# A change to a kernel

A Trainium2 kernel in raw Bass. Each change is traced through the code before it is run; then its result is given, and at the end why.

## The inputs

From the reference program:

~~~python
D_MODEL = 1024
BATCH = 1
SEQ = 256
DEPTH = 1
HEAD_DIM = 64
A_HEADS = 4
B_HEADS = 4
C_HEADS = 8
C_KV_HEADS = 2
A_W = A_HEADS * HEAD_DIM
B_W = B_HEADS * HEAD_DIM
C_QW = C_HEADS * HEAD_DIM
C_KVW = C_KV_HEADS * HEAD_DIM
N_BRANCH = 3
IN_SIZES = (A_W, A_W, A_W, B_W, B_W, B_W, B_HEADS, C_QW, C_KVW, C_KVW, D_MODEL, D_MODEL, D_MODEL)
IN_COLS = sum(IN_SIZES)
MOBA_BLOCK = 256
MOBA_TOPK = 3
Q_BLOCK = 128
WINDOW = 128
NUM_BUCKETS = 32
MAX_DISTANCE = 4096
D_FF = 2816
CONV_WIDTH = 3
EPS = 1e-6
NEG = -1e30
SCALE = HEAD_DIM ** -0.5
MEM_LEN = 256
D_MIX = D_MODEL
D_RWKV = D_MIX // 2
D_CONV = D_MIX - D_RWKV
RWKV_HEAD = 64
RWKV_HEADS = D_RWKV // RWKV_HEAD
CONV_WIDTH_2 = 31
DECAY_LORA = 64
AAA_LORA = 64
MV_LORA = 32
GATE_LORA = 128
XA_HEADS = 4
XA_HEAD_DIM = D_MODEL // XA_HEADS
D_FF_2 = -(-8 * D_MODEL // (3 * 256)) * 256
RMS_EPS = 1e-6
LN_EPS = 1e-5
GN_EPS = 64e-5
DECAY_SCALE = math.exp(-0.5)
N_RWKV_COLS = 3 * D_RWKV + DECAY_LORA + AAA_LORA + GATE_LORA
def setup_inputs(seed=0):
    out = dict(first_inputs(seed))
    for name, value in second_inputs(seed + 1).items():
        if name != "x":
            out[name + "_2"] = value
    return out
def setup_inputs(seed=0):
    import zlib
    import numpy as np
    out = dict(_drawn_inputs(seed))
    spreads = {}
    factors = {'sinks': 3.041, 'conv_b': 2.691, 'conv_ln_b_2': 4.463, 'k_k_2': 7.708, 'lnx_b_2': 5.841}
    for name, (base, spread) in spreads.items():
        noise = np.random.default_rng([zlib.crc32(name.encode()), seed]).standard_normal(out[name].shape)
        drawn = base * np.exp(spread * noise) if base else spread * noise
        out[name] = __import__('jax').numpy.asarray(drawn.astype(out[name].dtype))
    for name, factor in factors.items():
        out[name] = (out[name] * factor).astype(out[name].dtype)
    return out
~~~

## The kernel

This version passes the check below. Parts that the changes do not touch are left out, as marked.

~~~python
import math
from contextlib import ExitStack
import numpy as np
import concourse.bass as bass
from concourse import mybir
F32 = mybir.dt.float32
F32R = mybir.dt.float32r
ALU = mybir.AluOpType
ACT = mybir.ActivationFunctionType
AX = mybir.AxisListType
P = 128
T = 256
TT = T // P
D = 1024
KD = D // P
HD = 64
D_FF = 2816
FT = D_FF // P
PAIRS = FT // 2
# ... lines 20 to 24 left out
CHUNK = 64
CHUNKS = T // CHUNK
TAPS = 31
# ... lines 28 to 33 left out
MEM_A, MEM_B, MEM_C = 2, 5, 1
# ... lines 35 to 38 left out
FIRST_SLAB, _n = {}, 0
for _name, _count in STAGE_SLABS:
    FIRST_SLAB[_name] = _n
# ... lines 42 to 46 left out
FIRST_UNIT, _n = {}, 0
for _name, _count in STAGE_UNITS:
    FIRST_UNIT[_name] = _n
    _n += _count
UNIT_SIGNAL, _others = {}, 0
for _name, _count in STAGE_UNITS:
    for _i in range(_count):
# ... lines 54 to 59 left out
        if _slab is None:
            _others += 1
# ... lines 62 to 68 stand in the diff
for _name, _count in VEC_PARTS:
    VEC[_name] = _n
    _n += _count
# ... lines 72 to 77 stand in the diff
LEVELS = 6
# ... lines 79 to 93 stand in the diff
    MASKS[_name] = (_n, _count)
# ... lines 95 to 104 left out
MEM_DONE, _n = {}, 0
# ... lines 106 to 108 left out
def gate_place(i):
    stage = "gates_" + "abc"[i // 4]
    return FIRST_SLAB[stage] + i % 4, FIRST_UNIT[stage] + i % 4
def mem_place(i):
    stage, j = ("mem_a", i) if i < MEM_A else ("mem_b", i - MEM_A) if i < MEM_A + MEM_B else ("mem_c", i - MEM_A - MEM_B)
    return FIRST_SLAB[stage] + j, FIRST_UNIT[stage] + j + (stage == "mem_b" and j >= 2)
# ... lines 115 to 121 stand in the diff
    "dve_step",
# ... lines 123 to 134 left out
    "gc_ready", "gsq_ready", "gvar_ready", "grs_ready", "ginv_ready", "gb_ready", "gain_ready", "y_final",
# ... lines 136 to 143 stand in the diff
    def do(self, instruction):
        instruction.then_inc(self.semaphore, 1)
        self.count += 1
    def settle(self):
        if self.turn is None:
            self.engine.wait_ge(self.semaphore, self.count)
        else:
            self.engine.wait_ge(self.semaphore, self.turn * self.per_turn + self.count)
def build(nc, x_in, mem_in, weights, fb_w, pairs_vec, vec_in, rows_in, masks_in, late_in, onehot_in, table_in,
          row_small, lora_in, bias_scratch, out):
    with ExitStack() as ctx:
        def sb(name, shape, dt=F32, where=ctx):
            return where.enter_context(nc.sbuf_tensor(name, shape, dt))
        sems = {name: ctx.enter_context(nc.semaphore(name)) for name in SEMAPHORES}
        raw_in = [ctx.enter_context(nc.semaphore(f"raw_in_{s}")) for s in range(RAW)]
        out_freed = [sems["out_freed_0"], sems["out_freed_1"]]
        ps = ctx.enter_context(nc.psum_tensor("ps", [P, 8, 512], F32))
# ... lines 161 to 164 left out
        xn = sb("xn", [P, TT, D])
        shared = ExitStack()
        hT_hi = sb("hT_hi", [P, KD, T], F32R, shared)
        hT_lo = sb("hT_lo", [P, KD, T], F32R, shared)
        shared.close()
        tok = sb("tok", [P, 3, TT, 512])
# ... lines 171 to 176 stand in the diff
        stat = sb("stat", [P, 64])
# ... lines 178 to 202 left out
        hTm_hi = sb("hTm_hi", [P, KD, T], F32R)
        hTm_lo = sb("hTm_lo", [P, KD, T], F32R)
        feed = ExitStack()
# ... lines 206 to 212 stand in the diff
        glu = sb("glu", [P, 4, TAPS - 1 + T], F32, rwkv)
# ... lines 214 to 258 left out
        def bank(b):
            return ps[:, b, :]
        def banks(b, count):
            return ps[:, b:b + count, :].rearrange("p a n -> p (a n)")
        ident, ones_head, ones_all = m("ident"), m("ones_head"), m("ones_all")
        block = ctx.enter_context(nc.Block())
# ... lines 265 to 276 stand in the diff
                for s in range(RAW):
                    sp.wait_ge(sems["lo_ready"], turn * RAW + (s + 1))
                    src = weights[bass.ds(turn * RAW + (RAW + s), 1)].rearrange("a p n -> (a p) n")
                    sp.dma_start(raw[:, s, :], src).then_inc(raw_in[s], 16)
            for n in range((turns + 1) * RAW, SLABS):
# ... lines 282 to 301 stand in the diff
            pool.wait_ge(sems["bias_rows_out"], 32)
            for first, width in ((0, 2 * P), (2 * P, P)):
                src = bass.AP(bias_scratch.tensor, 0, [[1, P], [BIAS_ROW, 12], [1, width]])
                pool.dma_start(bias[:, :, first:first + width], src).then_inc(sems["bias_in"], 16)
            pool.wait_ge(sems["cum_row_ready"], 1)
            pool.dma_start(bias_scratch[12:16, 0:T], forget[:, 3, :]).then_inc(sems["cum_row_out"], 16)
# ... lines 308 to 321 stand in the diff
                                        taps.unsqueeze(2).broadcast_to([P, TAPS, 32]), ALU.mult)\
                    .then_inc(sems["taps_ready"], 1)
            pool.wait_ge(sems["x_ready"], X_READY["ln_f"] + TT)
# ... lines 325 to 337 stand in the diff
                    act.wait_ge(sems["slab_used"], n - SPLIT + 1 + SLABS_PER_TURN * turn)
                A(w_hi[:, n % SPLIT, :], raw[:, n % RAW, :], ACT.Copy).then_inc(sems["hi_ready"], 1)
            def splits(last):
# ... lines 341 to 353 stand in the diff
                    A(stat[:, 4 * q + TT + t:4 * q + TT + t + 1], stat[:, 4 * q + t:4 * q + t + 1], ACT.Sqrt,
# ... lines 355 to 367 stand in the diff
                return bank(u % 2)
            def evacuated(u, instruction):
# ... lines 370 to 380 stand in the diff
            act.wait_ge(sems["bias_ps_ready"], 1)
            A(bias_row[0:4, 0, :], ps[0:4, 6, 0:BIAS_ROW], ACT.Copy).then_inc(sems["bias_row_ready"], 1)
            A(bias_row[0:8, 1, :], ps[0:8, 7, 0:BIAS_ROW], ACT.Copy).then_inc(sems["bias_row_ready"], 1)
            n0, u0 = FIRST_SLAB["qkv"], FIRST_UNIT["qkv"]
# ... lines 385 to 412 left out
            def outputs(g):
                for o in (2 * g, 2 * g + 1):
                    act.wait_ge(sems["pv_ready"], o + 1)
                    A(oT_hi[:, o, :], ps[:, 6 + o % 2, 0:T], ACT.Copy).then_inc(sems["oT_hi_ready"], 1)
# ... lines 417 to 419 left out
            splits(n0 + 4)
# ... lines 421 to 426 stand in the diff
                for i in range(3 * g + 3, 3 * g + 6):
# ... lines 428 to 449 left out
                A(hT_hi[:, k, :], mg[:, k, :], ACT.Copy).then_inc(sems["hT_hi_ready"], 1)
# ... lines 451 to 453 left out
            sumsq("ln2", lambda t: x[:, t, :], x_tile("w_o"))
# ... lines 455 to 459 left out
            def up_pair(p, turn=0):
# ... lines 461 to 464 left out
                        act.wait_ge(sems["g_lo_ready"], p - 1 + 2 * turn)
# ... lines 466 to 474 left out
                A(ub[:, p % 2, 0, :, :], ub[:, p % 2, 0, :, :], ACT.Silu).then_inc(sems["silu_ready"], 1)
# ... lines 476 to 483 left out
            n_d, n_a = FIRST_SLAB["down"], FIRST_SLAB["mem_a"]
            splits(n_d + 3)
# ... lines 486 to 493 stand in the diff
                    dst, src = kmT[:, 2 * i:2 * i + 2, :].rearrange("p a n -> p (a n)"), unit(u)
# ... lines 495 to 507 stand in the diff
                for c, (dst, mu) in enumerate(tiles):
                    A(dst, src[:, c * T:(c + 1) * T], ACT.Copy, scale=omu[:, mu:mu + 1])\
                        .then_inc(sems["shift_base"], 1)
            def conv_out():
                act.wait_ge(sems["conv_mm"], 1)
                for i in range(4):
                    A(partial[:, i, :], bank(4 + i), ACT.Copy).then_inc(sems["conv_evac"], 1)
# ... lines 515 to 549 left out
                    A(rwide("P"), rwide("P"), ACT.Exp, scale=-DECAY_SCALE).then_inc(sems["decay_ready"], 1)
# ... lines 551 to 603 left out
                A(hT_hi[:, t, :], cacc[:, t, :], ACT.Copy).then_inc(sems["hT_hi_ready"], 1)
# ... lines 605 to 610 left out
            def acc_tile(name):
                return lambda t: (act.wait_ge(sems["acc_ready"], ACCS[name] + 1) if t == 0 else
                                  act.wait_ge(sems["slab_used"], ACC_END[name]))
            memory_until("gc")
            for t in range(4):
                act.wait_ge(sems["y_final"], t // 2 + 1)
                A(hT_hi[:, 4 + t, :], rt("kk", t), ACT.Copy).then_inc(sems["hT_hi_ready"], 1)
            splits(FIRST_SLAB["out2"] + 3)
# ... lines 619 to 627 stand in the diff
                splits(n0 + i + 1)
                evacuated(u0 + i, A(q2T[:, 2 * i:2 * i + 2, :].rearrange("p a n -> p (a n)"), unit(u0 + i), ACT.Copy,
                                    scale=(D // 4) ** -0.5))
            def cross_exps(h):
                act.wait_ge(sems["xnegmax"], h + 1)
                for qt in range(TT):
                    col = 2 * h + qt
                    A(xs[:, h, qt, :], ps[:, 2 + h % 2, qt * T:(qt + 1) * T], ACT.Exp, bias=cst[:, 8 + col:9 + col],
                      accum_out=cst[:, 16 + col:17 + col]).then_inc(sems["xprobs"], 1)
# ... lines 637 to 640 left out
                        .then_inc(sems["hT_hi_ready"], 1)
# ... lines 642 to 654 left out
            sumsq("y3", lambda t: banks(4 + 2 * t, 2), acc_tile("wo2"))
            sumsq("g4", lambda t: x[:, t, :], x_tile("y3"))
# ... lines 657 to 662 left out
                    act.wait_ge(sems["g_lo_ready"], PAIRS + p - 1 + 2 * turn)
# ... lines 664 to 679 left out
            sumsq("y5", lambda t: banks(4 + 2 * t, 2), acc_tile("down2"))
        @block.vector
        def _(dve):
            V = nc.vector
            step = Steps(dve, sems["dve_step"])
# ... lines 685 to 689 left out
            def splits(last):
                while next_slab[0] <= min(last, SLABS - 1):
                    split(next_slab[0])
                    next_slab[0] += 1
            def do(instruction):
                step.do(instruction)
            def settle():
                step.settle()
# ... lines 698 to 705 left out
            def inverse_rms(name, t):
                q = STATS[name]
                rms = stat[:, 4 * q + TT + t:4 * q + TT + t + 1]
                dve.wait_ge(sems["rms_ready"], TT * q + t + 1)
# ... lines 710 to 738 stand in the diff
                .then_inc(sems["fb_split"], 1)
            n0 = FIRST_SLAB["qkv"]
# ... lines 741 to 794 left out
            dve.wait_ge(sems["bias_in"], 32)
# ... lines 796 to 801 left out
            V.tensor_tensor_scan(out=forget[:, 3, :], data0=m("ones_all")[0:4, 0:1].broadcast_to([4, T]), data1=forget[:, 2, :],
                                 initial=0.0, op0=ALU.mult, op1=ALU.add).then_inc(sems["cum_row_ready"], 1)
# ... lines 804 to 875 left out
                        dve.wait_ge(sems["acc_ready"], ACCS[name] + 1)
                    else:
                        dve.wait_ge(sems["slab_used"], ACC_END[name])
                    V.tensor_tensor(x[:, t, :], x[:, t, :], banks(4 + 2 * t, 2), ALU.add).then_inc(sems["x_ready"], 1)
# ... lines 880 to 887 left out
                    .then_inc(sems["g_lo_ready"], 1)
# ... lines 889 to 923 left out
            next_slab[0] = FIRST_SLAB["down"] + 2
# ... lines 925 to 944 stand in the diff
# ... lines 945 to 990 left out
                        do(V.tensor_tensor_scan(out=rt("P", t), data0=m("scan"), data1=rt("w", t), initial=0.0,
                                                op0=ALU.mult, op1=ALU.add))
# ... lines 993 to 1012 left out
                    do(V.tensor_copy(pc[:, :, :], r4("P")[:, :, CHUNK - 1:T:CHUNK]))
# ... lines 1014 to 1155 left out
            for half in range(2):
                span = slice(half * 512, half * 512 + 512)
                dve.wait_ge(sems["gb_ready"], half + 1)
# ... lines 1159 to 1164 left out
            for t in range(4):
# ... lines 1166 to 1180 stand in the diff
            splits(FIRST_SLAB["wo2"])
# ... lines 1182 to 1188 left out
            def cross_low(h):
                dve.wait_ge(sems["hT_hi_ready"], KD * FILL["xa"] + 2 * h + 2)
# ... lines 1191 to 1193 left out
            for h in range(4):
# ... lines 1195 to 1202 left out
                if h >= 1:
# ... lines 1204 to 1210 stand in the diff
                n, u = FIRST_SLAB["gu2"] + 2 * p, FIRST_UNIT["gu2"] + 2 * p
# ... lines 1212 to 1222 left out
                gu_pair(2, turn)
# ... lines 1224 to 1230 stand in the diff
            def slab(n, turn=0):
                pe.wait_ge(sems["lo_ready"], n + 1 + SLABS_PER_TURN * turn)
                return w_hi[:, n % SPLIT, :], w_lo[:, n % SPLIT, :]
            def used(instruction):
                instruction.then_inc(sems["slab_used"], 1)
            def bank_free(u, turn=0):
                if u >= 2:
                    pe.wait_ge(out_freed[u % 2], u // 2 + 2 * turn)
            def operand(fill, k):
                pe.wait_ge(sems["hT_lo_ready"], KD * fill + k + 1)
            def three(dst, left, right, first, last):
                mm(dst, left[0], right[0], start=first, stop=False)
                mm(dst, left[0], right[1], start=False, stop=False)
                return mm(dst, left[1], right[0], start=False, stop=last)
            def features(n, u, fill, turn=0, tiles=2, between=None):
                bank_free(u, turn)
                hi, lo = slab(n, turn)
                for c in range(tiles):
                    if c and between:
                        between()
                    for k in range(KD):
                        if fill is not None and c == 0:
                            operand(fill, k)
                        w = slice(k * T + c * P, k * T + (c + 1) * P)
                        last = three(ps[:, u % 2, c * T:(c + 1) * T], (hi[:, w], lo[:, w]),
                                     (hT_hi[:, k, :], hT_lo[:, k, :]), k == 0, k == KD - 1)
# ... lines 1257 to 1273 stand in the diff
                    hi, lo = slab(n0 + i)
                    ready(i)
                    for t in range(TT):
# ... lines 1277 to 1285 left out
                        elif i == count - 1:
                            last.then_inc(sems["acc_ready"], 1)
            def token_narrow(n, u, first, width, between=None):
                hi, lo = slab(n)
                at = 0 if width == T else T
                for t in range(TT):
                    if t and between:
                        between()
                    for k in range(KD):
                        w = slice(k * T + first, k * T + first + width)
                        last = three(ps[:, u % 2, at + t * width:at + (t + 1) * width],
                                     [part[:, k, t * P:(t + 1) * P] for part in (hT_hi, hT_lo)],
# ... lines 1298 to 1304 stand in the diff
                .then_inc(sems["bias_ps_ready"], 1)
            n0, u0 = FIRST_SLAB["qkv"], FIRST_UNIT["qkv"]
            def qkv_slab(i, between=None):
                if i in (2, 5):
                    bank_free(u0 + i)
                    used(token_narrow(n0 + i, u0 + i, 0, T, between))
# ... lines 1311 to 1318 stand in the diff
                for k in range(KD):
                    w = slice(4 * k, 4 * k + 4)
                    last = three(ps[0:4, 6, 0:T], (fbw_hi[:, w], fbw_lo[:, w]), (hT_hi[:, k, :], hT_lo[:, k, :]),
# ... lines 1322 to 1327 stand in the diff
                    last = mm(ps[:, 2, 4 * t:4 * t + 4], forget[:, 3, t * P:(t + 1) * P], ident[0:4, 0:4], start=True,
# ... lines 1329 to 1335 left out
                    qtile, ktile = {"A": (pair, 2 + pair), "B": (4 + pair, 6 + pair), "C": (8 + 2 * (g - 2) + pair, 12)}[kind]
# ... lines 1337 to 1418 left out
            pe.wait_ge(sems["oT_lo_ready"], 8)
# ... lines 1420 to 1440 stand in the diff
                bank_free(u)
                hi, lo = slab(n)
                for c in range(2):
                    for k in range(KD):
                        part = slice(c * P, (c + 1) * P)
                        if i < 4:
                            w = slice(k * T + c * P, k * T + (c + 1) * P)
                            left, right = (hi[:, w], lo[:, w]), (hTm_hi[:, k, :], hTm_lo[:, k, :])
                        else:
                            w = slice(k * T, (k + 1) * T)
                            left, right = (hTm_hi[:, k, part], hTm_lo[:, k, part]), (hi[:, w], lo[:, w])
                        last = three(ps[:, u % 2, c * T:(c + 1) * T], left, right, k == 0, k == KD - 1)
                        if c == 1 and k == KD - 1:
                            used(last)
# ... lines 1455 to 1464 stand in the diff
                for i, (rows, j) in enumerate(((slice(0, 64), 0), (slice(64, 128), 0), (slice(0, 128), 1))):
# ... lines 1466 to 1505 left out
                last.then_inc(sems["conv_sum"], 1)
# ... lines 1507 to 1513 stand in the diff
                    pe.wait_ge(sems["kksq_ready"], 1)
# ... lines 1515 to 1669 left out
            def out_ready(i):
                if i == 1:
                    pe.wait_ge(sems["ginv_ready"], 1)
# ... lines 1673 to 1685 stand in the diff
# ... lines 1686 to 1713 left out
            for h in range(4):
# ... lines 1715 to 1717 left out
# ... lines 1718 to 1725 stand in the diff
    same = j // CHUNK == i // CHUNK
    parts = {"ident": j == i, "ones_head": same, "ones_all": np.ones((P, P))}
# ... lines 1728 to 1742 left out
    masks, late = (np.concatenate([parts[name] for name, _ in names], axis=1).astype(np.float32)
                   for names in (MASK_PARTS, LATE_PARTS))
# ... lines 1745 to 1753 left out
def kernel(**inputs):
# ... lines 1755 to 1765 left out
    up, gu = columns(v["w_up"][0]), columns(v["w_gu_2"][0])
# ... lines 1767 to 1778 left out
# ... lines 1779 to 1788 stand in the diff
# ... lines 1789 to 1791 left out
    masks, late, onehot = shape_constants()
# ... lines 1793 to 1804 left out
~~~

## The check

Each version is built for the chip and then run in the instruction-level simulator with its race detector on. The run must end, and the outputs must be finite and agree with the reference within bounds. A version can fail by a data race, a semaphore race, a deadlock, NaN or inf, wrong values, a read of memory that it has not written, or a refusal by the build. The simulator fills memory that was never written with NaN and refuses most reads of bytes that still belong to an earlier tile.

## Change 1, to the kernel above

~~~diff
--- before.py
+++ after.py
@@ -62,7 +62,7 @@
             UNIT_SIGNAL[FIRST_UNIT[_name] + _i] = ("out_ready", _others)
         else:
             UNIT_SIGNAL[FIRST_UNIT[_name] + _i] = ("slab_used", FIRST_SLAB[_name] + _slab + 1)
-VEC_PARTS = (("ln1", 8), ("ln2", 8), ("g0", 8), ("g2", 8), ("g4", 8), ("mem_g", 8), ("mu", 14),
+VEC_PARTS = (("mem_g", 8), ("mu", 14),
              ("tap", TAPS * 4), ("conv_b", 4), ("ln_g", 4), ("ln_b", 4), ("w0", 4), ("a0", 4),
              ("k_k", 4), ("k_a", 4), ("r_k", 4), ("lnx_g", 4), ("lnx_b", 4), ("b_f", 1))
 VEC, _n = {}, 0
@@ -72,6 +72,7 @@
 VECS = _n
 FILL = {"ln1": 0, "merged": 1, "ln2": 2, "mem": 3, "g0": 4, "mixed": 5, "g2": 6, "xa": 7, "g4": 8}
 TRANSPOSED = ("ln1", "ln2", "mem", "g0", "g2", "g4")
+NORM_GAINS = ("ln1", "ln2", "g0", "g2", "g4")
 STATS = {"ln1": 0, "ln2": 1, "mem": 2, "ln_f": 3, "g0": 4, "y1": 5, "g2": 6, "y3": 7, "g4": 8, "y5": 9}
 ACCS = {"w_o": 0, "down": 1, "out2": 2, "wo2": 3, "down2": 4}
 X_READY = {"w_o": 0, "down": 2, "ln_f": 4, "y1": 6, "y3": 8, "y5": 10}
@@ -79,15 +80,15 @@
 PE_TILES = 2
 TAP_GROUPS = 4
 TAPS_PER_GROUP = 8
-MASK_PARTS = (("ident", P), ("ones_head", P), ("ones_all", P), ("strict_st", CHUNK),
-              ("incl_st", CHUNK), ("ident_st", CHUNK), ("scan", T), ("eps", 1), ("ln_eps", 1), ("gn_eps", 1),
+MASK_PARTS = (("ident", P), ("eps", 1), ("ln_eps", 1), ("gn_eps", 1), ("ones_head", P), ("ones_all", P),
+              ("strict_st", CHUNK), ("incl_st", CHUNK), ("ident_st", CHUNK), ("scan", T),
               ("level0_t", CHUNK), *((f"level{i}", CHUNK) for i in range(LEVELS)),
               ("causal", 384))
 MASKS, _n = {}, 0
 for _name, _count in MASK_PARTS:
     MASKS[_name] = (_n, _count)
     _n += _count
-MASK_COLS = _n
+MASK_COLS, MASKS_FIRST = _n, P + 3
 LATE_PARTS = (("ident32", 32), ("heads", 32), ("center", P), ("spread", 4 * P))
 LATE_AT = _n = MASKS["causal"][0]
 for _name, _count in LATE_PARTS:
@@ -115,7 +116,7 @@
 ACC_END = {name: FIRST_SLAB[name] + dict(STAGE_SLABS)[name] for name in ACCS}
 HEAD_GROUPS = (("A", 0), ("B", 4), ("C", 8), ("C", 12))
 SEMAPHORES = (
-    "consts_in", "masks_ready", "x_in", "small_in", "bias_rows_out", "bias_in", "row_gain_in", "mem_in", "y_out",
+    "consts_in", "masks_ready", "x_in_0", "x_in_1", "small_in", "bias_rows_out", "bias_in", "row_gain_in", "norm_gain_in", "more_masks", "stat_set", "mem_in", "y_out",
     "hi_ready", "lo_ready", "slab_used",
     "out_ready", "out_freed_0", "out_freed_1", "acc_ready",
     "sumsq_ready", "rms_ready", "xn_ready", "xt_ready", "hT_hi_ready", "hT_lo_ready", "x_ready",
@@ -136,8 +137,8 @@
     "xs_ready", "xnegmax", "xprobs", "xnorm", "xpT_ready",
     "xpT_evac", "xpv_ready",
 )
-def transposed_bank(name, k):
-    return k // 2 if name == "mem" else 2 + k // 2 % 2
+def transposed_half(t, half):
+    return 2 + 2 * t + half
 class Steps:
     def __init__(self, engine, semaphore):
         self.engine, self.semaphore, self.count, self.turn, self.per_turn = engine, semaphore, 0, None, 0
@@ -171,6 +172,7 @@
         state = sb("state", [P, 2, 4, HD])
         spare = sb("spare", [P, 512])
         row_gain = sb("row_gain", [P, D])
+        pvec = sb("pvec", [P, PAIRS, 16])
         masks = sb("masks", [P, MASK_WIDTH])
         vec = sb("vec", [P, VECS])
         omu = sb("omu", [P, 14])
@@ -206,7 +208,7 @@
         gT_hi = sb("gT_hi", [P, FT, T], F32R, feed)
         gT_lo = sb("gT_lo", [P, FT, T], F32R, feed)
         ub = sb("ub", [P, 2, 2, 2, T], F32, feed)
-        pvec = sb("pvec", [P, PAIRS, 16], F32, feed)
+        norm_gain = sb("norm_gain", [P, D], F32, feed)
         feed.close()
         rwkv = ExitStack()
         rw = sb("rw", [P, 12, 4 * T], F32, rwkv)
@@ -265,12 +267,8 @@
         @block.sync
         def _(sp):
             for t in range(TT):
-                sp.dma_start(x[:, t, :], x_in[0, t * P:(t + 1) * P, :]).then_inc(sems["x_in"], 16)
+                sp.dma_start(x[:, t, :], x_in[0, t * P:(t + 1) * P, :]).then_inc(sems[f"x_in_{t}"], 16)
             for n in range(RAW):
-                if n == 0:
-                    sp.wait_ge(sems["x_in"], 16 * TT)
-                if n == 1:
-                    sp.wait_ge(sems["masks_ready"], 16)
                 sp.dma_start(raw[:, n, :], weights[n]).then_inc(raw_in[n], 16)
             turns = SLABS // RAW - 1
             with sp.Fori(0, turns) as turn:
@@ -282,20 +280,27 @@
                 sp.wait_ge(sems["lo_ready"], n - RAW + 1)
                 sp.dma_start(raw[:, n % RAW, :], weights[n]).then_inc(raw_in[n % RAW], 16)
             for t in range(TT):
-                sp.wait_ge(sems["x_ready"], X_READY["y5"] + t + 1)
-                sp.dma_start(out[0, t * P:(t + 1) * P, :], x[:, t, :]).then_inc(sems["y_out"], 16)
-            sp.wait_ge(sems["y_out"], 16 * TT)
+                for half in range(2):
+                    cols = slice(half * 512, half * 512 + 512)
+                    sp.wait_ge(sems["x_ready"], X_READY["y5"] + 2 * t + half + 1)
+                    sp.dma_start(out[0, t * P:(t + 1) * P, cols], x[:, t, cols]).then_inc(sems["y_out"], 16)
+            sp.wait_ge(sems["y_out"], 32 * TT)
         @block.gpsimd
         def _(pool):
-            pool.dma_start(vec[:, :], vec_in).then_inc(sems["consts_in"], 16)
+            def load_norm_gain(name):
+                n = 4 + NORM_GAINS.index(name)
+                pool.dma_start(norm_gain[:, :], rows_in[n].partition_broadcast(P)).then_inc(sems["norm_gain_in"], 16)
+            load_norm_gain("ln1")
             for src, dst in ((fb_w, fbw[:, :]), (onehot_in, onehot[:, :, :]), (table_in, table[:, :]),
                              (row_small.partition_broadcast(P), small[:, :])):
                 pool.dma_start(dst, src).then_inc(sems["small_in"], 16)
+            pool.dma_start(vec[:, :], vec_in).then_inc(sems["consts_in"], 16)
+            pool.dma_start(masks[:, MASKS_FIRST:MASK_COLS], masks_in[:, MASKS_FIRST:MASK_COLS])\
+                .then_inc(sems["more_masks"], 16)
             def load_row_gain(n, free_after):
                 if free_after:
                     pool.wait_ge(sems["x_ready"], free_after)
                 pool.dma_start(row_gain[:, :], rows_in[n].partition_broadcast(P)).then_inc(sems["row_gain_in"], 16)
-            load_row_gain(0, 0)
             pool.wait_ge(sems["bias_row_ready"], 2)
             pool.dma_start(bias_scratch[0:4, :], bias_row[0:4, 0, :]).then_inc(sems["bias_rows_out"], 16)
             pool.dma_start(bias_scratch[4:12, :], bias_row[0:8, 1, :]).then_inc(sems["bias_rows_out"], 16)
@@ -308,14 +313,17 @@
             pool.wait_ge(sems["cum_row_out"], 16)
             src = bass.AP(bias_scratch.tensor, 12 * BIAS_ROW, [[0, P], [BIAS_ROW, 4], [1, T]])
             pool.dma_start(sc[:, 1, :, P:384], src).then_inc(sems["cum_in"], 16)
-            pool.wait_ge(sems["x_ready"], X_READY["w_o"] + TT)
+            load_row_gain(0, 0)
             pool.dma_start(pvec[:, :, :], pairs_vec).then_inc(sems["pvec_in"], 16)
+            pool.wait_ge(sems["slab_used"], FIRST_SLAB["w_o"])
+            load_norm_gain("ln2")
             pool.wait_ge(sems["xt_ready"], 4 * (TRANSPOSED.index("ln2") + 1))
+            load_norm_gain("g0")
             for t in range(TT):
                 pool.dma_start(xn[:, t, :], mem_in[0, t * P:(t + 1) * P, :]).then_inc(sems["mem_in"], 16)
             pool.dma_start(masks[:, LATE_AT:LATE_AT + LATE_COLS], late_in).then_inc(sems["late_in"], 16)
             pool.wait_ge(sems["late_in"], 16)
-            pool.wait_ge(sems["x_ready"], X_READY["down"] + TT)
+            pool.wait_ge(sems["g_lo_ready"], PAIRS)
             for t in range(PE_TILES):
                 taps = vec[:, VEC["tap"] + t:VEC["tap"] + 4 * TAPS:4]
                 nc.gpsimd.tensor_tensor(tap_diag[t], m("ident32").unsqueeze(1).broadcast_to([P, TAPS, 32]),
@@ -325,13 +333,17 @@
             pool.dma_start(lora_w[:, :, :], lora_in).then_inc(sems["lora_in"], 16)
             pool.wait_ge(sems["lora_out"], 3)
             load_row_gain(1, 0)
+            pool.wait_ge(sems["hT_lo_ready"], KD * FILL["mixed"] + 4)
+            load_norm_gain("g2")
             load_row_gain(2, X_READY["y1"] + TT)
+            pool.wait_ge(sems["xn_ready"], TT * (TRANSPOSED.index("g2") + 1))
+            load_norm_gain("g4")
             load_row_gain(3, X_READY["y3"] + TT)
         @block.scalar
         def _(act):
             A = nc.scalar.activation
             next_slab = [0]
-            act.dma_start(masks[:, 0:MASK_COLS], masks_in).then_inc(sems["masks_ready"], 16)
+            act.dma_start(masks[:, 0:MASKS_FIRST], masks_in[:, 0:MASKS_FIRST]).then_inc(sems["masks_ready"], 16)
             def split(n, turn=0):
                 act.wait_ge(raw_in[n % RAW], 16 * (n // RAW + 1) + 16 * turn)
                 if n >= SPLIT:
@@ -341,13 +353,16 @@
                 while next_slab[0] <= min(last, SLABS - 1):
                     split(next_slab[0])
                     next_slab[0] += 1
-            def sumsq(name, src, waits=None):
+            def sumsq(name, src, waits=None, between=None):
                 q = STATS[name]
                 for t in range(TT):
+                    if t and between:
+                        between()
                     if waits:
                         waits(t)
-                    A(ub[:, 1, :, :, :].rearrange("p a b n -> p (a b n)") if name == "mem" else xn[:, t, :], src(t), ACT.Square,
-                      accum_out=stat[:, 4 * q + t:4 * q + t + 1]).then_inc(sems["sumsq_ready"], 1)
+                    unused = (ub[:, 1, :, :, :].rearrange("p a b n -> p (a b n)") if name == "mem" else
+                              banks(2, 2) if name[0] == "y" else xn[:, t, :])
+                    A(unused, src(t), ACT.Square, accum_out=stat[:, 4 * q + t:4 * q + t + 1]).then_inc(sems["sumsq_ready"], 1)
                     if name == "ln1":
                         act.wait_ge(sems["masks_ready"], 16)
                     act.wait_ge(sems["sumsq_ready"], TT * q + t + 1)
@@ -355,13 +370,20 @@
                       scale=1.0 / D, bias=m("eps")).then_inc(sems["rms_ready"], 1)
             def x_tile(name):
                 return lambda t: act.wait_ge(sems["x_ready"], X_READY[name] + t + 1)
-            def fill_normed(name):
-                z, col = TRANSPOSED.index(name), VEC["mem_g" if name == "mem" else name]
-                dst = hTm_hi if name == "mem" else hT_hi
+            def fill_memory():
+                z, col = TRANSPOSED.index("mem"), VEC["mem_g"]
                 for k in range(KD):
                     act.wait_ge(sems["xt_ready"], 4 * z + k // 2 + 1)
-                    A(dst[:, k, :], ps[:, transposed_bank(name, k), k % 2 * T:k % 2 * T + T], ACT.Copy,
+                    A(hTm_hi[:, k, :], ps[:, k // 2, k % 2 * T:k % 2 * T + T], ACT.Copy,
                       scale=vec[:, col + k:col + k + 1]).then_inc(sems["hT_hi_ready"], 1)
+            def fill_normed(name, tiles=range(TT)):
+                z = TRANSPOSED.index(name)
+                for t in tiles:
+                    for half in range(2):
+                        act.wait_ge(sems["xt_ready"], 4 * z + 2 * t + half + 1)
+                        A(hT_hi[:, 4 * half:4 * half + 4, t * P:(t + 1) * P],
+                          bank(transposed_half(t, half)).rearrange("p (k n) -> p k n", k=4), ACT.Copy)\
+                            .then_inc(sems["hT_hi_ready"], 2)
             def unit(u, turn=0):
                 signal, count = UNIT_SIGNAL[u]
                 act.wait_ge(sems[signal], count + 4 * turn)
@@ -370,11 +392,12 @@
                 instruction.then_inc(out_freed[u % 2], 1)
             def wait_unit(u):
                 act.wait_ge(out_freed[u % 2], u // 2 + 1)
-            act.wait_ge(sems["x_in"], 16 * TT)
-            sumsq("ln1", lambda t: x[:, t, :])
+            act.wait_ge(sems["stat_set"], 1)
+            A(stat[:, 61:62], stat[:, 60:61], ACT.Sqrt)
+            sumsq("ln1", lambda t: x[:, t, :], lambda t: act.wait_ge(sems[f"x_in_{t}"], 16))
+            fill_normed("ln1", (0,))
             splits(0)
-            act.wait_ge(sems["consts_in"], 16)
-            fill_normed("ln1")
+            fill_normed("ln1", (1,))
             splits(1)
             act.wait_ge(sems["small_in"], 64)
             A(fbw_hi[:, :], fbw[:, :], ACT.Copy).then_inc(sems["fb_hi"], 1)
@@ -421,6 +444,7 @@
             act.wait_ge(sems["z_ready"], 1)
             A(forget[:, 1, :], forget[:, 1, :], ACT.Exp).then_inc(sems["e_ready"], 1)
             act.wait_ge(sems["e_ready"], 1)
+            act.wait_ge(sems["more_masks"], 16)
             A(forget[:, 1, :], forget[:, 1, :], ACT.Ln, bias=m("ones_all")[0:4, 0:1]).then_inc(sems["log1p_ready"], 1)
             for g in range(2):
                 exps(g, (0, 1))
@@ -486,8 +510,8 @@
             act.wait_ge(sems["mem_in"], 32)
             sumsq("mem", lambda t: xn[:, t, :])
             splits(n_d + 6)
-            fill_normed("mem")
-            splits(n_a + MEM_A - 1)
+            fill_memory()
+            splits(n_a)
             def memory_out(i):
                 u = mem_place(i)[1]
                 if i < 4:
@@ -495,13 +519,13 @@
                 else:
                     dst, src = vm[:, :, (i - 4) * T:(i - 3) * T], unit(u).rearrange("p (t n) -> p t n", t=TT)
                 evacuated(u, A(dst, src, ACT.Copy))
-            sumsq("ln_f", lambda t: x[:, t, :], x_tile("down"))
+            sumsq("ln_f", lambda t: x[:, t, :], x_tile("down"), lambda: splits(n_a + 1))
             sumsq("g0", lambda t: x[:, t, :], x_tile("ln_f"))
-            memory_out(0)
-            splits(FIRST_SLAB["in2"])
+            for i in range(MEM_A - 1):
+                memory_out(i)
+                splits(n_a + i + 2)
             fill_normed("g0")
-            for i in range(1, MEM_A):
-                memory_out(i)
+            memory_out(MEM_A - 1)
             splits(FIRST_SLAB["in2"] + 1)
             def mix_base(u, tiles):
                 src = unit(u)
@@ -619,9 +643,8 @@
             splits(FIRST_SLAB["mem_c"])
             sumsq("y1", lambda t: banks(4 + 2 * t, 2), acc_tile("out2"))
             sumsq("g2", lambda t: x[:, t, :], x_tile("y1"))
-            for i in range(8 - MEM_C, 8):
-                memory_out(i)
             splits(FIRST_SLAB["wq"])
+            memory_out(7)
             fill_normed("g2")
             n0, u0 = FIRST_SLAB["wq"], FIRST_UNIT["wq"]
             for i in range(4):
@@ -710,29 +733,43 @@
                 do(V.reciprocal(rms, rms))
                 settle()
                 return rms
-            def normed(name, src=None):
+            def normed(name):
                 for t in range(TT):
-                    V.tensor_scalar(xn[:, t, :], (x if src is None else src)[:, t, :], inverse_rms(name, t), None,
-                                    ALU.mult).then_inc(sems["xn_ready"], 1)
-            def fill_normed(name):
-                z, col = FILL[name], VEC["mem_g" if name == "mem" else name]
-                low, high = (hTm_lo, hTm_hi) if name == "mem" else (hT_lo, hT_hi)
+                    inverse = inverse_rms(name, t)
+                    dve.wait_ge(sems["norm_gain_in"], 16 * (NORM_GAINS.index(name) + 1))
+                    V.scalar_tensor_tensor(out=xn[:, t, :], in0=x[:, t, :], scalar=inverse, in1=norm_gain[:, :],
+                                           op0=ALU.mult, op1=ALU.mult).then_inc(sems["xn_ready"], 1)
+            def fill_normed(name, tiles=range(TT)):
+                for t in tiles:
+                    for half in range(2):
+                        dve.wait_ge(sems["hT_hi_ready"], KD * FILL[name] + 4 * t + 2 * half + 2)
+                        ks, cols = slice(4 * half, 4 * half + 4), slice(t * P, (t + 1) * P)
+                        V.tensor_tensor(hT_lo[:, ks, cols], bank(transposed_half(t, half)).rearrange("p (k n) -> p k n", k=4),
+                                        hT_hi[:, ks, cols].bitcast(F32), ALU.subtract).then_inc(sems["hT_lo_ready"], 2)
+            def normed_memory():
+                for t in range(TT):
+                    V.tensor_scalar(xn[:, t, :], xn[:, t, :], inverse_rms("mem", t), None, ALU.mult)\
+                        .then_inc(sems["xn_ready"], 1)
+            def fill_memory():
+                z, col = FILL["mem"], VEC["mem_g"]
                 for k in range(KD):
                     if k % 2 == 0:
                         dve.wait_ge(sems["hT_hi_ready"], KD * z + k + 2)
-                    V.scalar_tensor_tensor(out=low[:, k, :], in0=ps[:, transposed_bank(name, k), k % 2 * T:k % 2 * T + T],
-                                           scalar=vec[:, col + k:col + k + 1], in1=high[:, k, :].bitcast(F32),
+                    V.scalar_tensor_tensor(out=hTm_lo[:, k, :], in0=ps[:, k // 2, k % 2 * T:k % 2 * T + T],
+                                           scalar=vec[:, col + k:col + k + 1], in1=hTm_hi[:, k, :].bitcast(F32),
                                            op0=ALU.mult, op1=ALU.subtract).then_inc(sems["hT_lo_ready"], 1)
             def fill_low(fill, k, src):
                 dve.wait_ge(sems["hT_hi_ready"], KD * fill + k + 1)
                 V.tensor_tensor(hT_lo[:, k, :], src, hT_hi[:, k, :].bitcast(F32), ALU.subtract)\
                     .then_inc(sems["hT_lo_ready"], 1)
+            V.memset(stat[:, 60:61], 1.0).then_inc(sems["stat_set"], 1)
             normed("ln1")
+            fill_normed("ln1", (0,))
             splits(0)
+            fill_normed("ln1", (1,))
+            splits(1)
             dve.wait_ge(sems["consts_in"], 16)
-            dve.wait_ge(sems["masks_ready"], 16)
-            fill_normed("ln1")
-            splits(1)
+            dve.wait_ge(sems["more_masks"], 16)
             do(V.tensor_scalar(omu[:, :], vec[:, VEC["mu"]:VEC["mu"] + 14], -1.0, 1.0, ALU.mult, ALU.add))
             dve.wait_ge(sems["fb_hi"], 1)
             V.tensor_tensor(fbw_lo[:, :], fbw[:, :], fbw_hi[:, :].bitcast(F32), ALU.subtract)\
@@ -925,20 +962,21 @@
             g_low(0, PAIRS - 1)
             n_d, n_a = FIRST_SLAB["down"], FIRST_SLAB["mem_a"]
             splits(n_d + 4)
-            normed("mem", xn)
+            normed_memory()
             splits(n_d + 6)
-            fill_normed("mem")
+            fill_memory()
             splits(n_a)
             add_acc("down")
-            splits(n_a + MEM_A - 1)
             dve.wait_ge(sems["row_gain_in"], 16)
             for t in range(TT):
+                if t:
+                    splits(n_a + 1)
                 V.scalar_tensor_tensor(out=x[:, t, :], in0=x[:, t, :], scalar=inverse_rms("ln_f", t),
                                        in1=row_gain[:, :], op0=ALU.mult, op1=ALU.mult).then_inc(sems["x_ready"], 1)
-            do(V.memset(glu[:, :, 0:TAPS - 1], 0.0))
             normed("g0")
             splits(FIRST_SLAB["in2"])
             fill_normed("g0")
+            do(V.memset(glu[:, :, 0:TAPS - 1], 0.0))
             n0, u0 = FIRST_SLAB["in2"], FIRST_UNIT["in2"]
             splits(n0 + 1)
             next_tap = [0]
@@ -1166,15 +1204,20 @@
                 dve.wait_ge(sems["y_final"], t // 2 + 1)
                 fill_low(FILL["mixed"], 4 + t, rt("kk", t))
             splits(n_o + 2)
-            def add_normed(name, acc, gain):
+            def add_normed(name, gain, between=None, parts=1):
                 dve.wait_ge(sems["row_gain_in"], 16 * (gain + 1))
                 for t in range(TT):
-                    do(V.scalar_tensor_tensor(out=xn[:, t, :], in0=banks(4 + 2 * t, 2), scalar=inverse_rms(name, t),
-                                              in1=row_gain[:, :], op0=ALU.mult, op1=ALU.mult))
-                    settle()
-                    V.tensor_tensor(x[:, t, :], x[:, t, :], xn[:, t, :], ALU.add).then_inc(sems["x_ready"], 1)
+                    dve.wait_ge(sems["sumsq_ready"], TT * STATS[name] + t + 1)
+                    do(V.tensor_tensor(xn[:, t, :], banks(4 + 2 * t, 2), row_gain[:, :], ALU.mult))
+                    if t and between:
+                        between()
+                    inverse = inverse_rms(name, t)
+                    for part in range(parts):
+                        cols = slice(part * D // parts, (part + 1) * D // parts)
+                        V.scalar_tensor_tensor(out=x[:, t, cols], in0=xn[:, t, cols], scalar=inverse, in1=x[:, t, cols],
+                                               op0=ALU.mult, op1=ALU.add).then_inc(sems["x_ready"], 1)
             splits(FIRST_SLAB["mem_c"])
-            add_normed("y1", "out2", 1)
+            add_normed("y1", 1)
             normed("g2")
             splits(FIRST_SLAB["wq"])
             fill_normed("g2")
@@ -1204,7 +1247,7 @@
                     cross_low(h - 1)
             cross_low(3)
             splits(FIRST_SLAB["gu2"])
-            add_normed("y3", "wo2", 2)
+            add_normed("y3", 2)
             normed("g4")
             fill_normed("g4")
             def gu_pair(p, turn=0):
@@ -1224,7 +1267,7 @@
             next_slab[0] = FIRST_SLAB["down2"] + 1
             g_low(1, PAIRS - 1)
             splits(SLABS - 1)
-            add_normed("y5", "down2", 3)
+            add_normed("y5", 3, parts=2)
         @block.tensor
         def _(pe):
             mm = nc.tensor.matmul
@@ -1257,17 +1300,40 @@
                 return last
             def unit_done(instruction):
                 instruction.then_inc(sems["out_ready"], 1)
-            def transposes(name, tiles=range(KD)):
+            def transposes(name, t):
                 z = TRANSPOSED.index(name)
-                pe.wait_ge(sems["xn_ready"], TT * (z + 1))
-                for k in tiles:
-                    if k >= 4 and k % 2 == 0 and name != "mem":
-                        operand(FILL[name], k - 3)
+                pe.wait_ge(sems["xn_ready"], TT * z + t + 1)
+                for half in range(2):
+                    for k in range(4):
+                        last = nc.tensor.transpose(ps[:, transposed_half(t, half), k * P:(k + 1) * P],
+                                                   xn[:, t, (4 * half + k) * P:(4 * half + k + 1) * P], ident)
+                    last.then_inc(sems["xt_ready"], 1)
+            def transpose_memory():
+                pe.wait_ge(sems["xn_ready"], TT * (TRANSPOSED.index("mem") + 1))
+                for k in range(KD):
                     for t in range(TT):
-                        last = nc.tensor.transpose(ps[:, transposed_bank(name, k), k % 2 * T + t * P:k % 2 * T + (t + 1) * P],
+                        last = nc.tensor.transpose(ps[:, k // 2, k % 2 * T + t * P:k % 2 * T + (t + 1) * P],
                                                    xn[:, t, k * P:(k + 1) * P], ident)
                     if k % 2:
                         last.then_inc(sems["xt_ready"], 1)
+            def features_by_token(n, u, name, between):
+                bank_free(u)
+                hi, lo = slab(n)
+                for t in range(TT):
+                    if t:
+                        between()
+                    cols = slice(t * P, (t + 1) * P)
+                    for c in range(2):
+                        for k in range(KD):
+                            if c == 0 and k % 4 == 0:
+                                operand(FILL[name], 4 * t + k // 2 + 1)
+                            w = slice(k * T + c * P, k * T + (c + 1) * P)
+                            last = three(ps[:, u % 2, c * T + t * P:c * T + (t + 1) * P], (hi[:, w], lo[:, w]),
+                                         (hT_hi[:, k, cols], hT_lo[:, k, cols]), k == 0, k == KD - 1)
+                return last
+            def first_slab(stage, name):
+                transposes(name, 0)
+                used(features_by_token(FIRST_SLAB[stage], FIRST_UNIT[stage], name, lambda: transposes(name, 1)))
             def token_products(name, left, ready):
                 n0, count = FIRST_SLAB[name], dict(STAGE_SLABS)[name]
                 for i in range(count):
@@ -1298,7 +1364,8 @@
                                      (hi[:, w], lo[:, w]), k == 0, k == KD - 1)
                 return last
             pe.wait_ge(sems["masks_ready"], 16)
-            transposes("ln1")
+            transposes("ln1", 0)
+            transposes("ln1", 1)
             pe.wait_ge(sems["small_in"], 64)
             mm(ps[0:4, 6, 0:BIAS_ROW], table[:, 0:4], onehot[:, 0, :], start=True, stop=True)
             mm(ps[0:8, 7, 0:BIAS_ROW], table[:, 4:12], onehot[:, 1, :], start=True, stop=True)\
@@ -1311,8 +1378,10 @@
                 elif i == 6:
                     features(n0 + i, u0 + i, None, tiles=1)
                     used(token_narrow(n0 + i, u0 + i, P, P))
+                elif i == 0:
+                    used(features_by_token(n0, u0, "ln1", lambda: None))
                 else:
-                    used(features(n0 + i, u0 + i, FILL["ln1"] if i == 0 else None, between=between))
+                    used(features(n0 + i, u0 + i, None, between=between))
             def forget_gates():
                 pe.wait_ge(sems["fb_split"], 1)
                 pe.wait_ge(sems["bias_row_ready"], 2)
@@ -1322,6 +1391,7 @@
                                  k == 0, k == KD - 1)
                 last.then_inc(sems["fb_ready"], 1)
             def forget_sums():
+                pe.wait_ge(sems["more_masks"], 16)
                 pe.wait_ge(sems["cum_row_ready"], 1)
                 pe.wait_ge(sems["scores_freed"], 2)
                 for t in range(TT):
@@ -1420,21 +1490,20 @@
             project(2)
             hT = (hT_hi, hT_lo)
             token_products("w_o", hT, lambda i: operand(FILL["merged"], 2 * i + 1))
-            transposes("ln2")
-            def feed_loop(name, fill):
+            def feed_loop(name, norm):
                 n0, u0 = FIRST_SLAB[name], FIRST_UNIT[name]
-                for j in range(2):
-                    used(features(n0 + j, u0 + j, fill if j == 0 else None))
+                first_slab(name, norm)
+                used(features(n0 + 1, u0 + 1, None))
                 with pe.Fori(0, (PAIRS - 1) // 2) as turn:
                     for j in range(2, 6):
                         used(features(n0 + j, u0 + j, None, turn))
             gT = (gT_hi, gT_lo)
-            feed_loop("up", FILL["ln2"])
+            feed_loop("up", "ln2")
             def down_ready(i):
                 if i == 5:
                     for u in (FIRST_UNIT["mem_a"] - 2, FIRST_UNIT["mem_a"] - 1):
                         pe.wait_ge(out_freed[u % 2], u // 2 + 1)
-                    transposes("mem")
+                    transpose_memory()
                 pe.wait_ge(sems["g_lo_ready"], i + 1)
             def memory_slab(i):
                 n, u = mem_place(i)
@@ -1455,10 +1524,13 @@
                         yield
             token_products("down", gT, down_ready)
             operand(FILL["mem"], KD - 1)
-            for i in range(MEM_A):
-                for _ in memory_slab(i):
-                    pass
-            transposes("g0")
+            def memory_slabs(first, last, name):
+                for i in range(first, last):
+                    for j, _ in enumerate(memory_slab(i)):
+                        if name and i == last - 1 and j == 7:
+                            transposes(name, 0)
+                            transposes(name, 1)
+            memory_slabs(0, MEM_A, "g0")
             def loras():
                 pe.wait_ge(sems["lora_in"], 16)
                 pe.wait_ge(sems["lora_ready"], 2)
@@ -1507,7 +1579,9 @@
             n0, u0 = FIRST_SLAB["in2"], FIRST_UNIT["in2"]
             pe.wait_ge(sems["late_in"], 16)
             for i in range(11):
-                used(features(n0 + i, u0 + i, FILL["g0"] if i == 0 else None))
+                if i == 0:
+                    operand(FILL["g0"], KD - 1)
+                used(features(n0 + i, u0 + i, None))
                 if i == 2:
                     loras()
                 elif i == 6:
@@ -1673,13 +1747,11 @@
                     spread(2, "gb_ready")
                 operand(FILL["mixed"], 2 * i + 1)
             token_products("out2", hT, out_ready)
-            for i in range(8 - MEM_C, 8):
-                for _ in memory_slab(i):
-                    pass
-            transposes("g2")
+            memory_slabs(7, 8, None)
             n0, u0 = FIRST_SLAB["wq"], FIRST_UNIT["wq"]
-            for i in range(4):
-                used(features(n0 + i, u0 + i, FILL["g2"] if i == 0 else None))
+            first_slab("wq", "g2")
+            for i in range(1, 4):
+                used(features(n0 + i, u0 + i, None))
             for u in (u0 + 2, u0 + 3):
                 pe.wait_ge(out_freed[u % 2], u // 2 + 1)
             def cross_scores(h):
@@ -1718,8 +1790,7 @@
                 if h < 3:
                     cross_transposes(h + 1)
             token_products("wo2", hT, lambda i: operand(FILL["xa"], 7))
-            transposes("g4")
-            feed_loop("gu2", FILL["g4"])
+            feed_loop("gu2", "g4")
             token_products("down2", gT, lambda i: pe.wait_ge(sems["g_lo_ready"], PAIRS + i + 1))
 def shape_constants():
     j, i = np.arange(P)[:, None], np.arange(P)[None, :]
@@ -1779,10 +1850,10 @@
     pairs_vec = taps.reshape(4, 2, PAIRS, 2, P).transpose(4, 2, 1, 3, 0).reshape(P, PAIRS, 16)
     gains = v["norm_gains_2"][0]
     vec = np.concatenate([a.reshape(-1, P) for a in (
-        v["ln1"], v["ln2"], gains[0], gains[2], gains[4], v["mem_norm_g_2"], v["mu_first_2"], v["conv_w_2"][0],
+        v["mem_norm_g_2"], v["mu_first_2"], v["conv_w_2"][0],
         v["conv_b_2"], v["conv_ln_g_2"], v["conv_ln_b_2"], v["w0_2"], v["a0_2"], v["k_k_2"], v["k_a_2"],
         v["r_k_2"], v["lnx_g_2"], v["lnx_b_2"], np.pad(v["b_f"][0], (0, P - 4)))]).T
-    rows_vec = np.stack([v["ln_f"], gains[1], gains[3], gains[5]])
+    rows_vec = np.stack([v["ln_f"], gains[1], gains[3], gains[5], v["ln1"][0], v["ln2"][0], gains[0], gains[2], gains[4]])
     rel = v["rel_bias"]
     table = np.concatenate([np.concatenate([rel[:, 0:4], rel[:, 4:][:, pair_order]], axis=1),
                             np.ones((1, 12), np.float32)])
~~~

### Trace

1. Hunks in order.
- `VEC_PARTS` loses five gains; `NORM_GAINS` is new; `rows_vec` gains rows 4 to 8.
- `MASK_PARTS` is reordered; `MASKS_FIRST = P + 3` = 131 columns: ident, eps, ln_eps, gn_eps.
- New semaphores: `x_in_0`, `x_in_1`, `norm_gain_in`, `more_masks`, `stat_set`.
- `transposed_half(t, half)` gives banks 2,3 for t=0 and 4,5 for t=1 (before: banks 2,3, except for "mem").
- `pvec` moves out of `feed`; `norm_gain` [P, 1024] enters `feed`, which overlaps the `rwkv` buffers.
- SP: one semaphore per x tile, four output DMAs.
- Pool: five `load_norm_gain`, split mask load, earlier `row_gain` and `pvec` loads, `tap_diag` waits on `g_lo_ready`.
- ACT: `sumsq` dumps "y" squares into `banks(2, 2)`; `fill_normed` goes per token tile; a warm-up Sqrt on `stat[:, 60:62]`.
- DVE: `normed` reads `norm_gain`; `add_normed` is rewritten; the `glu` memset moves.
- PE: `transposes(name, t)`, `features_by_token`, `first_slab`, `memory_slabs`.

2. Counts. `xt_ready` gains 2 per tile, 4 per name, matching `4 * z + 2 * t + half + 1`. `hT_hi_ready` gains 2 four times, 8 = KD per fill. DVE waits `KD * fill + 4t + 2half + 2`: 2, 4, 6, 8. `operand(fill, 4t + k//2 + 1)` waits 2, 4 (t=0) and 6, 8 (t=1), each value reached by one increment. `x_ready` ends at 10 + 4 = 14, SP waits 11 to 14, `y_out` 64 = 4 × 16. All agree.

3. Start-up. ACT waits `stat_set` before the Sqrt of column 60; `STATS` columns end at 4·9+3 = 39, so 60 and 61 are clear of them. `eps` is column 128, inside the first mask load, waited on under `name == "ln1"`. `rows_in[4]` is `v["ln1"][0]`, matching `4 + index`. ACT runs fill(0), split 0, fill(1); PE does both transposes without a slab, so there is no cycle. `vec` is now waited on only by DVE; ACT first reads it in `fill_memory`, far behind `lo_ready` chains that pass DVE's `consts_in` wait. PE's `small_in` wait stands before the bias matmuls. Lines between the start and `forget_sums` are left out, so whether they read masks cannot be checked.

4. Does `norm_gain_in` meet ambiguous increments? Load "ln2" follows `slab_used >= FIRST_SLAB["w_o"]`, long after DVE's wait for 16. Load "g0" follows `xt_ready >= 8`, which follows `xn_ready` 4, so both the wait for 32 and the reads of the ln2 gain are complete. Load "g4" follows `xn_ready >= 10`, the last read of the g2 gain. One load is in flight at a time.

5. Does `norm_gain` collide with `rwkv` data? In `feed`, `gT_hi` and `gT_lo` take 22·256·4 = 22528 B each, `ub` 8192 B, so `norm_gain` spans bytes 53248 to 57344 from the common base. `rw` is 12·1024·4 = 49152 B; `glu` is 4·286·4 = 4576 B, bytes 49152 to 53728 if it directly follows `rw`, as the line numbers indicate. The overlap is the tail of `glu`, elements 1024 to 1143, that is tile 3 columns 166 to 285. The memset touches columns 0 to 29 of each tile, ending at element 887, byte 52704, and now comes after `normed("g0")` anyway. `glu` data comes from "in2" units, after the g0 fill. Load "g2" waits for `hT_lo_ready >= 44`, the four conv tiles of the mixed fill, so the convolution is over. The buffers declared after `glu` (bytes 53728 to 57344), and any later scope, are left out; their last reads cannot be checked.

6. Banks 4,5 for t=1 transposes: these hold the accumulation `banks(4 + 2 * t, 2)` for t=0. For ln2, `transposes(.., 1)` waits `xn_ready` for t=1, which DVE raises after `add_acc` read banks 4 to 7, via `x_ready`, `sumsq`, `rms_ready`. For g0, g2, g4 the same chain holds through `add_acc("down")` or `add_normed`. Closed by the `xn_ready` wait.

7. `features_by_token` groups in bank `u % 2`: (t0,c0), (t0,c1), (t1,c0), (t1,c1) occupy columns 0, 256, 128, 384. Each group of 24 matmuls finishes before the next `start=True`; clearing bits leaves finished data intact, as the Trainium skill, PSUM — Partial Sum Buffer, states. The transposes in `between` target banks 4,5. Layout `c*T + t*P` equals that of `features`. Since `transposes(name, 1)` sits after `slab(n)`, the split of that slab must precede fill(1): "wq" has `splits(FIRST_SLAB["wq"])` before `fill_normed` on both engines, "gu2" on DVE as printed; the lines for "up" are left out.

8. `memory_slabs(0, 2, "g0")`: at j == 7 of slab i=1 both transposes are issued. `MEM_A - 1` = 1, so ACT runs `memory_out(0)`, `splits(n_a + 2)`, fill. Split n_a+2 may wait on `slab_used`; if SPLIT is 2 it needs slab n_a used, which precedes. DVE's `splits(n_a + 1)` sits in the ln_f loop at t=1, matching ACT's `between`. PE needs slab n_a+1, then `xn_ready`; DVE supplies them in that order. The value of `SPLIT` is left out; `yield` is in the k loop depth, so j reaches 7. Transposes write banks 2 to 5 while the slab's unit is in bank 0 or 1.

9. `sumsq("y1")` writes `banks(2, 2)` from ACT while reading banks 4 to 7. Earlier users of banks 2,3: PE work precedes `acc_ready` in matmul order, and the readers of `spread` outputs feed `y_final`, awaited by ACT earlier. For y3 the probability reads precede the xa fill; for y5 the g4 fill is long over. Consecutive ACT writes to banks 2,3 at t=0 and t=1 are separated by the `sumsq_ready` wait. The next PE write, `transposes("g2", 0)`, follows `xn_ready`, behind `sumsq("g2")` on ACT. One PSUM input and one PSUM fp32 output on ACT is legal.

10. `add_normed`. DVE waits `sumsq_ready` for (name, t), so ACT has finished reading banks 4+2t before DVE reads them; ACT's Square for t=1 reads banks 6,7 while DVE reads 4,5. The write of `xn` is under `do`, and `inverse_rms` calls `settle()` with the running count, which covers it before the read. With `parts=2` the two halves are disjoint. The `xn` write no longer follows `rms_ready` but `sumsq_ready`; the PE transposes that read `xn` earlier finished before the accumulation. `sumsq("g2")` writes `xn[:, t]` after `x_ready` for t, the read's own completion. The arithmetic is x + (acc·gain)·inverse, the same product.

11. Pool moves. `pvec` is now persistent, so its early load is free; growth is under 5 KiB, total not formable. `load_row_gain(0, 0)` still precedes DVE's wait for 16. `tap_diag` now waits `g_lo_ready >= 11`, while "down" still reads `gT`; the storage of `tap_diag` is left out, so this overlap is undecided.

12. Weighing. No printed line gives a certain fault. Open points are the bytes under `norm_gain` after `glu`, the storage of `tap_diag` and early mask reads, each a possible race. The riskiest new access is the t=1 transpose into banks 4,5, closed by `pe.wait_ge(sems["xn_ready"], TT * z + t + 1)`. The forecast is a pass, with a data race as the likeliest alternative.

Verdict before the run: it passes the check (chance of passing: 57 in 100).

### Result

The version passed the check.

## Why change 1 passed

A near version failed with a data race:

~~~text
PsumBankConflict: PSUM bank conflict (core 0): Activation READ(ps) and the earlier DVE READ(ps) both use PSUM bank 4, partitions 0-31, and nothing orders them: the earlier instruction is DVE instruction #543 and engine Activation is only synchronized with DVE instructions through #541.
Prior Instruction I-2160 : DVE TensorTensor wait:S[acc_ready]>=3 out=[dt.float32@xn_set:[[2048, 128], [1, 1024]]] in=[dt.float32@ps_set+2048:[[4096, 128], [1, 1024]], dt.float32@row_gain_set:[[1024, 128], [1, 1024]]] op=AluOpType.mult  update:S[dve_step]++1
[cut]
~~~

From that version to this one:

~~~diff
--- before.py
+++ after.py
@@ -1205,11 +1205,8 @@
                 fill_low(FILL["mixed"], 4 + t, rt("kk", t))
             splits(n_o + 2)
-            def add_normed(name, acc, gain, between=None, parts=1):
+            def add_normed(name, gain, between=None, parts=1):
                 dve.wait_ge(sems["row_gain_in"], 16 * (gain + 1))
                 for t in range(TT):
-                    if t == 0:
-                        dve.wait_ge(sems["acc_ready"], ACCS[acc] + 1)
-                    else:
-                        dve.wait_ge(sems["slab_used"], ACC_END[acc])
+                    dve.wait_ge(sems["sumsq_ready"], TT * STATS[name] + t + 1)
                     do(V.tensor_tensor(xn[:, t, :], banks(4 + 2 * t, 2), row_gain[:, :], ALU.mult))
                     if t and between:
@@ -1221,5 +1218,5 @@
                                                op0=ALU.mult, op1=ALU.add).then_inc(sems["x_ready"], 1)
             splits(FIRST_SLAB["mem_c"])
-            add_normed("y1", "out2", 1)
+            add_normed("y1", 1)
             normed("g2")
             splits(FIRST_SLAB["wq"])
@@ -1251,5 +1248,5 @@
             cross_low(3)
             splits(FIRST_SLAB["gu2"])
-            add_normed("y3", "wo2", 2)
+            add_normed("y3", 2)
             normed("g4")
             fill_normed("g4")
@@ -1271,5 +1268,5 @@
             g_low(1, PAIRS - 1)
             splits(SLABS - 1)
-            add_normed("y5", "down2", 3, parts=2)
+            add_normed("y5", 3, parts=2)
         @block.tensor
         def _(pe):
~~~

The exposed place is the rewritten `add_normed`. Its PSUM read of `banks(4 + 2 * t, 2)` now comes before `inverse_rms`. In the kernel before the change, that read took `scalar=inverse_rms(name, t)`, so the wait on `rms_ready` put it behind ScalarE's Square of the same banks.

The change restores the order with `dve.wait_ge(sems["sumsq_ready"], TT * STATS[name] + t + 1)`: 11 and 12 for "y1". The Square itself increments that semaphore and waits on `acc_tile` first, so VectorE follows both the matmuls and ScalarE's read.

The near version waited on `acc_ready` and `slab_used` instead. These order VectorE after TensorE only. The message names I-2160, the product with `row_gain` under `acc_ready>=3`, which is `ACCS["out2"] + 1`: "y1", t=0, banks 4 and 5. The Activation read is likely the Square of `sumsq("y1", ...)` at t=0, released by the same `acc_ready` count.

The deciding rule comes from the Trainium skill, PSUM — Partial Sum Buffer: two engines on one bank and quadrant at once collide, reads against reads included, and colliding readers mostly get wrong data. The message agrees with the page. The pass is a simulator result; the chip is not run.

The trace in hindsight. Step 10 decided it: it named the `sumsq_ready` wait as what keeps VectorE off the banks that ScalarE reads, the line that the near version lacks. Step 12 ranked the t=1 transposes as riskiest instead.

One item of step 1 is false: it lists an earlier `row_gain` load, but the diff moves `load_row_gain(0, 0)` later, behind the load under `cum_in`; only the `pvec` load comes earlier.

The pass settles, for the simulator, the open doubts: the bytes under `norm_gain` past `glu` (step 5), the storage of `tap_diag` (step 11), the early mask reads (step 3) and the split order for "up" (step 7).

Steps 5, 7, 8, 9 and 11 rested on left-out lines. That `glu` directly follows `rw` in step 5 is borne out by the line numbers (212 and 213); step 8 assumed a value for `SPLIT`.

To carry over. When a VectorE read of PSUM is moved ahead of the wait that ordered it behind ScalarE's read of the same banks, check that a wait on ScalarE's own increment remains. A wait on the matmul alone releases both readers together, and two readers of one bank and quadrant collide.
